# A change to a kernel

A Trainium2 kernel in Tile. Each change is traced through the code before it is run; then its result is given, and at the end why.

## The inputs

From the reference program:

~~~python
D_MODEL = 1024
BATCH = 1
SEQ = 256
DEPTH = 1
CHUNK = 64
Q_BLOCK = 2 * CHUNK
HEAD_DIM = 64
CONV_CH = 256
CONV_W = 3
SB_HEADS = 6
FOX_HEADS = 6
SB_DIM = SB_HEADS * HEAD_DIM
FOX_DIM = FOX_HEADS * HEAD_DIM
D_MIX = CONV_CH + SB_DIM + FOX_DIM
D_IN = 3 * CONV_CH + 3 * SB_DIM + 3 * FOX_DIM + FOX_HEADS
N_MOD = 6
N_EXPERTS = 32
TOP_K = 4
D_EXPERT = D_MODEL
SWIGLU_ALPHA = 1.702
SWIGLU_LIMIT = 7.0
EPS = 1e-6
kernel_name = 'hybrid_conv_stickbreak_fox_moe_adaln'
_drawn_inputs = setup_inputs
def setup_inputs(seed: int = 0) -> dict:
    key = jax.random.key(seed)
    ks = jax.random.split(key, 24)
    nrm = jax.random.normal
    f32 = jnp.float32
    L, D, E = DEPTH, D_MODEL, N_EXPERTS
    return {
        'x': nrm(ks[0], (BATCH, SEQ, D), f32),
        'c': nrm(ks[1], (BATCH, D), f32),
        'norm1_g': 1.0 + 0.05 * nrm(ks[2], (L, D), f32),
        'w_ada': 0.5 * D ** -0.5 * nrm(ks[3], (L, D, N_MOD * D), f32),
        'b_ada': 0.02 * nrm(ks[4], (L, N_MOD * D), f32),
        'w_in': D ** -0.5 * nrm(ks[5], (L, D, D_IN), f32),
        'conv_w': CONV_W ** -0.5 * nrm(ks[6], (L, CONV_W, CONV_CH), f32),
        'sb_q_g': 1.0 + 0.05 * nrm(ks[7], (L, HEAD_DIM), f32),
        'sb_k_g': 1.0 + 0.05 * nrm(ks[8], (L, HEAD_DIM), f32),
        'fox_q_g': 1.0 + 0.05 * nrm(ks[9], (L, HEAD_DIM), f32),
        'fox_k_g': 1.0 + 0.05 * nrm(ks[10], (L, HEAD_DIM), f32),
        'fox_f_b': 2.0 + 0.5 * nrm(ks[11], (L, FOX_HEADS), f32),
        'out_norm_g': 1.0 + 0.05 * nrm(ks[12], (L, D_MIX), f32),
        'w_out': D_MIX ** -0.5 * nrm(ks[13], (L, D_MIX, D), f32),
        'norm2_g': 1.0 + 0.05 * nrm(ks[14], (L, D), f32),
        'router_w': D ** -0.5 * nrm(ks[15], (L, D, E), f32),
        'router_b': 0.01 * nrm(ks[16], (L, E), f32),
        'w_mlp1': D ** -0.5 * nrm(ks[17], (L, E, D, 2 * D_EXPERT), f32),
        'b_mlp1': 0.01 * nrm(ks[18], (L, E, 2 * D_EXPERT), f32),
        'w_mlp2': D_EXPERT ** -0.5 * nrm(ks[19], (L, E, D_EXPERT, D), f32),
        'b_mlp2': 0.01 * nrm(ks[20], (L, E, D), f32),
    }
def setup_inputs(seed=0):
    import zlib
    import numpy as np
    out = dict(_drawn_inputs(seed))
    spreads = {}
    factors = {'sb_q_g': 5.896,
     'sb_k_g': 6.644,
     'fox_q_g': 6.262,
     'fox_k_g': 5.046,
     'router_b': 3.484,
     'b_mlp1': 28.214,
     'b_mlp2': 34.867}
    for name, (base, spread) in spreads.items():
        noise = np.random.default_rng([zlib.crc32(name.encode()), seed]).standard_normal(out[name].shape)
        drawn = base * np.exp(spread * noise) if base else spread * noise
        out[name] = __import__('jax').numpy.asarray(drawn.astype(out[name].dtype))
    for name, factor in factors.items():
        out[name] = (out[name] * factor).astype(out[name].dtype)
    return out
~~~

## The kernel

This version passes the check below.

~~~python
from contextlib import ExitStack, nullcontext
import concourse.bass as bass
import concourse.tile as tile
from concourse import mybir
from concourse.masks import make_identity
from concourse._compat import with_exitstack
F32 = mybir.dt.float32
F32R = mybir.dt.float32r
BF16 = mybir.dt.bfloat16
I32 = mybir.dt.int32
U32 = mybir.dt.uint32
AF = mybir.ActivationFunctionType
ALU = mybir.AluOpType
AX = mybir.AxisListType
PSUM = bass.MemoryType.PSUM
P = 128
D = 1024
KD = D // P
S = 256
NT = S // P
NE = 32
TOPK = 4
HD = 64
EPS = 1e-6
BIG = -1.0e30
CH = 2048
KINDS = {"l": 5, "h": 8, "x": 2, "c": 3}
RING = "xcclhhhhhhcxhhllll"
CAP = 64
MORE = ((64, 32), (96, 64), (160, 64), (224, 32))
C_C, C_N1, C_N2, C_ON, C_CW, C_G = 0, 8, 16, 24, 32, 38
C_FB, C_RB, C_BC = 42, 48, 80
NP1 = 128
NB = 3 * D
def bcast(ap, n):
    return ap.rearrange("p (a o) -> p a o", o=1).to_broadcast([ap.shape[0], ap.shape[1], n])
@with_exitstack
def trunk(ctx: ExitStack, tc: tile.TileContext, x_d, p1_d, p2_d, be_d, ada_d, win_d, wout_d, w1_d, w2_d, out_d):
    nc = tc.nc
    const = ctx.enter_context(tc.tile_pool(name="const", bufs=1))
    ring = ctx.enter_context(tc.tile_pool(name="ring", bufs=2))
    tmp = ctx.enter_context(tc.tile_pool(name="tmp", bufs=2))
    sm = ctx.enter_context(tc.tile_pool(name="sm", bufs=2))
    psA = ctx.enter_context(tc.tile_pool(name="psA", bufs=2, space=PSUM))
    psB = ctx.enter_context(tc.tile_pool(name="psB", bufs=2, space=PSUM))
    def big(kind, name):
        return ring.tile([P, CH], F32, tag=kind, bufs=KINDS[kind], name=name)
    def t4(name):
        return tmp.tile([P, 1536], F32, tag="t4", bufs=1, name=name)
    def t2k(name, dtype=F32):
        return tmp.tile([P, 512], dtype, tag="t2", name=name)
    def t4o(name):
        return tmp.tile([P, 1024], F32, tag="o", name=name)
    def t1k(name):
        return sm.tile([P, 256], F32, tag="aT", bufs=4, name=name)
    def pa(name):
        return psA.tile([P, 2, 512], F32, tag="A", name=name)
    def pj(name):
        return psB.tile([P, 512], F32, tag="J", name=name)
    def pb(name):
        return psB.tile([P, 512], F32, tag="B", name=name)
    last = []
    def mm(out, lhsT, rhs, start, stop):
        last[:] = [nc.tensor.matmul(out, lhsT, rhs, start=start, stop=stop, skip_group_check=True).ins]
    def turn(out, in_):
        last[:] = [nc.tensor.transpose(out, in_, ident).ins]
    def queue(*stages):
        for stage in stages:
            with tc.issue_after(last[0]) if last else nullcontext():
                stage()
    def mm3(out, lhsT, rhs, start, stop):
        for i, j in ((0, 0), (0, 1), (1, 0)):
            mm(out, lhsT[i].bitcast(F32R), rhs[j].bitcast(F32R), start and i + j == 0, stop and i == 1)
    def load(src, name, p=P):
        t = big("l", name)[0:p, 0:src.shape[1]]
        nc.sync.dma_start(t, src)
        return t
    def split(t, name):
        hi, lo = big("h", f"{name}h"), big("h", f"{name}l")
        for i in range(2):
            cs = slice(i * CH // 2, (i + 1) * CH // 2)
            nc.scalar.copy(hi[:, cs].bitcast(F32R), t[:, cs])
            nc.vector.tensor_tensor(lo[:, cs].bitcast(F32R), t[:, cs], hi[:, cs], op=ALU.subtract)
        return hi, lo
    def view(pair, pattern, **kw):
        return tuple(t.rearrange(pattern, **kw) for t in pair)
    nc.scalar.preload_act_table_set("natural_log_exp_and_others")
    p1 = const.tile([P, NP1], F32, name="p1")
    nc.scalar.dma_start(p1, p1_d)
    xr = const.tile([P, NT, D], F32, name="xr")
    nc.sync.dma_start(xr, x_d.rearrange("(t p) d -> p t d", p=P))
    fw, ba, rw = (t1k(n) for n in ("fw", "ba", "rw"))
    ident = const.tile([P, P], F32, name="ident")
    make_identity(nc, ident)
    ident3 = const.tile([3 * NE, NE], BF16, name="ident3")
    for i in range(3):
        r = slice(i * NE, (i + 1) * NE)
        nc.vector.tensor_copy(ident3[r, :], ident[r, r])
    one = const.tile([P, 1], F32, name="one")
    nc.vector.memset(one, 1.0)
    masks = big("c", "masks").rearrange("p (n c) -> p n c", c=P)
    nones, LT, NGE, zero, BD = (masks[:, i, :] for i in range(5))
    ONGT = masks[:, 5:7, :]
    NSB = masks[:, 7:10, :]
    NFX = masks[:, 10:13, :]
    ones = ONGT[:, 0, :]
    nc.vector.memset(ones, 1.0)
    nc.vector.memset(nones, -1.0)
    nc.vector.memset(zero, 0.0)
    def keep(out, src, fill, sign, op):
        nc.gpsimd.affine_select(out=out, in_=src, compare_op=op, fill=fill, base=0,
                                pattern=[[-sign, P]], channel_multiplier=sign)
    LE = const.tile([P, P], F32, name="LE")
    keep(LE, ones, 0.0, -1, ALU.is_ge)
    keep(LT, ones, 0.0, -1, ALU.is_gt)
    keep(NGE, nones, 0.0, 1, ALU.is_ge)
    keep(ONGT[:, 1, :], ones, 0.0, 1, ALU.is_gt)
    GT = ONGT[:, 1, :]
    for t, sign, op in ((NSB, -1, ALU.is_gt), (NFX, 1, ALU.is_ge)):
        nc.vector.memset(t[:, 1, :], 0.0)
        for b in (0, 2):
            keep(t[:, b, :], zero, BIG, sign, op)
    nc.vector.memset(BD, 0.0)
    nc.vector.memset(BD[0:64, 0:64], 1.0)
    nc.vector.memset(BD[64:128, 64:128], 1.0)
    SEL = const.tile([P, 1], F32, name="SEL")
    nc.vector.memset(SEL, 0.0)
    for j in range(4):
        nc.vector.memset(SEL[32 * j:32 * j + 1, :], 1.0)
    SELE = const.tile([P, NE], F32, name="SELE")
    for j in range(4):
        r = slice(32 * j, 32 * j + 32)
        nc.vector.tensor_copy(SELE[r, :], ident[r, r])
    SEL6 = SELE[:, 0:6]
    slots = const.tile([P, CAP + 32], F32, name="slots")
    iote = const.tile([P, NE], F32, name="iote")
    for t, base in ((slots, 1), (iote, 0)):
        n = t.shape[1]
        ints = t2k(f"iota{base}", I32)[:, 0:n]
        nc.gpsimd.iota(ints, pattern=[[1, n]], base=base, channel_multiplier=0)
        nc.vector.tensor_copy(t, ints)
    epsc = const.tile([P, 1], F32, name="epsc")
    nc.vector.memset(epsc, EPS)
    def rsqrt_mean(out, in_, n):
        nc.scalar.activation(out, in_, AF.Ln, scale=1.0 / n, bias=epsc)
        nc.scalar.activation(out, out, AF.Exp, scale=-0.5)
    hT2 = tuple(big("c", f"hT{i}").rearrange("p (k s) -> p k s", k=KD) for i in "hl")
    ada, win, wout, raw = {}, {}, {}, {}
    order = "a0 a4 w0 a1 a5 w6 a2 a6 a3 a7 p0 w1 w7 p1 p2 w2 w3 a8 a12 w4 a9 a16 w5 a10 a13 w8 a11 a17 b0 w9 a14 a18 w10 b1 a20 a15 w11 a19 a21 a22 a23 o0 o1 o2 o3"
    for name in order.split():
        kind, c = name[0], int(name[1:])
        if kind == "p":
            nc.sync.dma_start((fw, ba, rw)[c], p2_d[c])
        elif kind == "b":
            raw[c] = load(be_d[:, 2 * D * c:min(NB, 2 * D * c + 2 * D)], name, 3 * NE)
        else:
            tiles, src = {"a": (ada, ada_d), "w": (win, win_d), "o": (wout, wout_d)}[kind]
            tiles[c] = load(src[c], name)
    parts = {}
    silu = const.tile([P, KD], F32, name="silu")
    nc.scalar.activation(silu, p1[:, C_C:C_C + KD], AF.Exp, scale=-1.0)
    nc.vector.tensor_scalar(silu, silu, 1.0, None, op0=ALU.add)
    nc.vector.reciprocal(silu, silu)
    nc.vector.tensor_mul(silu, silu, p1[:, C_C:C_C + KD])
    def ada_pe(c, ps):
        w = ada[c].rearrange("p (k n) -> p k n", k=KD)
        for h in range(2):
            for j in range(4):
                k = 2 * j + h
                mm(ps[32 * j:32 * j + 32, :], silu[:, k:k + 1].to_broadcast([P, 32]), w[:, k, :], h == 0, h == 1)
    def ada_dve(c):
        w = ada[c].rearrange("p (k n) -> p k n", k=KD)
        part = sm.tile([P, 256], F32, tag="partp", bufs=3, name=f"part{c}")
        nc.vector.tensor_scalar(part, w[:, 0], silu[:, 0:1], None, op0=ALU.mult)
        for k in range(1, KD):
            nc.vector.scalar_tensor_tensor(part, w[:, k], silu[:, k:k + 1], part, op0=ALU.mult, op1=ALU.add)
        return part
    def ada_cols(m, c, cols, gain, ps, parts, add):
        for i, part in enumerate(parts):
            for j in range(2):
                mm(ps[:, 2 * i + j:2 * i + j + 1], part[:, j * P:(j + 1) * P], add, True, True)
        cs = slice(2 * c, 2 * c + 2)
        bias = p1[:, C_BC + 8 * m:C_BC + 8 * m + 16].rearrange("p (m k) -> p m k", m=2)
        nc.vector.tensor_tensor(cols[:, :, cs], ps.rearrange("p (m k) -> p m k", m=2), bias[:, :, cs], op=ALU.add)
        nc.vector.scalar_tensor_tensor(cols[:, 1, cs], cols[:, 1, cs], 1.0, p1[:, gain + 2 * c:gain + 2 * c + 2],
                                       op0=ALU.add, op1=ALU.mult)
    xn = big("x", "xn").rearrange("p (t d) -> p t d", t=NT)
    hT = big("x", "hT").rearrange("p (k s) -> p k s", k=KD)
    for t in range(NT):
        ss = sm.tile([P, 1], F32, tag="ss", name=f"n1ss{t}")
        nc.scalar.activation(t4(f"n1j{t}")[:, 0:D], xr[:, t, :], AF.Square, accum_out=ss)
        rsqrt_mean(ss, ss, D)
        nc.vector.tensor_scalar(xn[:, t, :], xr[:, t, :], ss, None, op0=ALU.mult)
    ts1 = const.tile([P, 2, KD], F32, name="ts1")
    t1, s1 = ts1[:, 0, :], ts1[:, 1, :]
    turned1 = {}
    def turn1(c):
        turned1[c] = pb(f"hTps{c}").rearrange("p (k s) -> p k s", k=2)
        for i in range(2):
            for t in range(NT):
                k = 2 * c + i
                turn(turned1[c][:, i, t * P:(t + 1) * P], xn[:, t, k * P:(k + 1) * P])
    def ada1(c):
        parts[c] = pa(f"adaps{c}"), t2k(f"part{c}").rearrange("p (m n) -> p m n", m=2)
        ps, part = parts[c]
        for m in range(2):
            ada_pe(4 * m + c, ps[:, m, 0:256])
        nc.scalar.copy(part, ps[:, :, 0:256])
    def modulated1(c):
        ps, part = parts.pop(c)
        ada_cols(0, c, ts1, C_N1, ps[:, 0, 256:260], (part[:, 0, :], part[:, 1, :]), SEL)
        for i in range(2):
            k = 2 * c + i
            tr = turned1[c][:, i, :]
            nc.vector.tensor_scalar(hT[:, k, :], tr, s1[:, k:k + 1], t1[:, k:k + 1], op0=ALU.mult, op1=ALU.add)
            nc.scalar.copy(hT2[0][:, k, :].bitcast(F32R), hT[:, k, :])
            nc.vector.tensor_tensor(hT2[1][:, k, :].bitcast(F32R), hT[:, k, :], hT2[0][:, k, :], op=ALU.subtract)
    gains = const.tile([P, 4], F32, name="gains")
    nc.vector.tensor_copy(gains, p1[:, C_G:C_G + 4])
    for j in (0, 2):
        nc.vector.tensor_scalar(gains[:, j:j + 1], p1[:, C_G + j:C_G + j + 1], HD ** -0.5, None, op0=ALU.mult)
    class Proj:
        def __init__(self, c, ps=None):
            self.c, self.ps = c, pj(f"pr{c}") if ps is None else ps
            self.w = view(split(win[c], f"win{c}"), "p (k n) -> p k n", k=KD)
            self.k = 0
        def steps(self, n=KD):
            a, b = (hT2, self.w) if 6 <= self.c <= 8 else (self.w, hT2)
            for k in range(self.k, self.k + n):
                for j in range(2):
                    mm3(self.ps[:, j * S:(j + 1) * S], [x[:, k, j * P:(j + 1) * P] for x in a], [x[:, k, :] for x in b],
                        k == 0 and j == 0, k == KD - 1)
            self.k += n
            return self.ps
    def proj(c):
        return Proj(c).steps()
    def v_cols(ps, c):
        at = (c - 6) * S
        nc.scalar.copy(v[:, :, at:at + S], ps.rearrange("p (t n) -> p t n", t=NT))
    def qk_norm(ps, i):
        sq = t2k(f"qksq{i}")
        nc.scalar.activation(sq, ps, AF.Square)
        ps2 = pb(f"qkss{i}")
        mm(ps2, BD, sq, True, True)
        rsqrt_mean(sq, ps2, HD)
        mixer, pair = i // 3, i % 3
        for j in range(2):
            nc.vector.scalar_tensor_tensor(qk[mixer][:, 2 * pair + j, :], ps[:, j * S:(j + 1) * S],
                                           gains[:, 2 * mixer + j:2 * mixer + j + 1],
                                           sq[:, j * S:(j + 1) * S], op0=ALU.mult, op1=ALU.mult)
    def two(t):
        return t[:, 0:768].rearrange("p (h s) -> p h s", h=2), t[:, 1024:1792].rearrange("p (h s) -> p h s", h=2)
    def sb_scores(pair):
        q, k = qk[0][:, 2 * pair, :], qk[0][:, 2 * pair + 1, :]
        ps = pa(f"sb{pair}")
        for blk in range(2):
            for j in range(2):
                r = slice(64 * j, 64 * j + 64)
                if blk == 0:
                    mm(ps[:, j, 0:256], k[r, 0:P], q[r, :], True, False)
                else:
                    mm(ps[:, j, 256:384], k[r, P:S], q[r, P:S], False, True)
        z = ps[:, :, 0:384]
        e, r = two(big("h", f"sbt{pair}"))
        nc.scalar.activation(e, z, AF.Abs)
        nc.scalar.activation(e, e, AF.Exp, scale=-1.0)
        nc.scalar.activation(e, e, AF.Ln, bias=1.0)
        nc.vector.scalar_tensor_tensor(r, z, 0.0, e, op0=ALU.max, op1=ALU.add)
        for b in (0, 2):
            blk_ = r[:, :, b * P:(b + 1) * P]
            nc.vector.tensor_mul(blk_, blk_, LT.rearrange("p (o s) -> p o s", o=1).to_broadcast([P, 2, P]))
        return ps, e, r
    def sb_weights(ps, e, r):
        for j in range(2):
            mm(ps[:, j, 0:384], NGE, r[:, j, :], False, False)
            mm(ps[:, j, P:S], nones, r[:, j, 256:384], False, True)
        for j in range(2):
            nc.vector.tensor_tensor(e[:, j, :], ps[:, j, 0:384], NSB.rearrange("p b s -> p (b s)"), op=ALU.add)
        nc.scalar.activation(e, e, AF.Exp)
        return e
    def values(w, chunk):
        ps = pb(f"pv{chunk}")
        head = 2 * (chunk - 2)
        for t in range(NT):
            for j in range(2):
                o = ps[64 * j:64 * j + 64, 0:256] if t == 0 else ps[64 * j:64 * j + 64, P:S]
                rhs = w[:, j, 0:256] if t == 0 else w[:, j, 256:384]
                mm(o, v[:, t, (head + j) * HD:(head + j + 1) * HD], rhs, t == 0, t == 1)
        sq = t4o(f"hn{chunk}")
        nc.scalar.copy(sq[:, 512:512 + S], ps[:, 0:S])
        nc.scalar.activation(sq[:, 0:S], sq[:, 512:512 + S], AF.Square)
        return sq
    def head_norm(sq, chunk):
        ps = pb(f"hnps{chunk}")
        mm(ps[:, 0:S], BD, sq[:, 0:S], True, True)
        rsqrt_mean(sq[:, 256:256 + S], ps[:, 0:S], HD)
        nc.vector.scalar_tensor_tensor(yT[:, chunk, :], sq[:, 512:512 + S], p1[:, C_ON + chunk:C_ON + chunk + 1],
                                       sq[:, 256:256 + S], op0=ALU.mult, op1=ALU.mult)
    logf = const.tile([P, NT, 6], F32, name="logf")
    def forget_gate():
        ps = pb("flog")
        for h in range(2):
            for j in range(4):
                k = 2 * j + h
                mm(ps[32 * j:32 * j + 32, :S], fw[:, 32 * k:32 * k + 32], hT[:, k, :], h == 0, h == 1)
        part = sm.tile([P, 256], F32, tag="part", name="flogp")
        nc.scalar.copy(part, ps[:, :S])
        ps = pb("flogt")
        for t in range(NT):
            mm(ps[:, 8 * t:8 * t + 6], part[:, t * P:(t + 1) * P], SEL6, True, True)
        f = sm.tile([P, NT, 6], F32, tag="f", name="f")
        g = sm.tile([P, NT, 6], F32, tag="f", name="g")
        nc.vector.tensor_tensor(f, ps[:, 0:16].rearrange("p (t n) -> p t n", t=NT)[:, :, 0:6],
                                p1[:, C_FB:C_FB + 6].rearrange("p (o n) -> p o n", o=1).to_broadcast([P, NT, 6]),
                                op=ALU.add)
        nc.scalar.activation(g, f, AF.Abs)
        nc.scalar.activation(g, g, AF.Exp, scale=-1.0)
        nc.scalar.activation(g, g, AF.Ln, bias=1.0)
        nc.vector.scalar_tensor_tensor(logf, f, 0.0, g, op0=ALU.min, op1=ALU.subtract)
    def fox_scores(pair):
        q, k = qk[1][:, 2 * pair, :], qk[1][:, 2 * pair + 1, :]
        tt = big("h", f"fxt{pair}")
        fa = tt[:, 0:512].rearrange("p (j t s) -> p j t s", j=2, t=2)
        w = tt[:, 1024:1792].rearrange("p (h s) -> p h s", h=2)
        for j in range(2):
            for t in range(NT):
                nc.vector.tensor_scalar(fa[:, j, t, :], LE, logf[:, t, 2 * pair + j:2 * pair + j + 1], None, op0=ALU.mult)
        ps = pa(f"fx{pair}")
        for blk in range(2):
            for j in range(2):
                r = slice(64 * j, 64 * j + 64)
                if blk == 0:
                    mm(ps[:, j, 0:P], q[r, 0:P], k[r, 0:P], True, False)
                else:
                    mm(ps[:, j, P:384], q[r, P:S], k[r, :], False, False)
        for j in range(2):
            h = 2 * pair + j
            mm(ps[:, j, 0:P], fa[:, j, 0, :], GT, False, False)
            mm(ps[:, j, P:S], logf[:, 0, h:h + 1].to_broadcast([P, P]), GT, False, False)
            mm(ps[:, j, P:384], fa[:, j, 1, :], ONGT.rearrange("p b s -> p (b s)"), False, True)
        st = sm.tile([P, 2, 3, 2], F32, tag="st", name=f"st{pair}")
        for j in range(2):
            nc.vector.tensor_tensor(w[:, j, :], ps[:, j, 0:384], NFX.rearrange("p b s -> p (b s)"), op=ALU.add)
            for b, cols in ((0, slice(0, P)), (1, slice(P, 384))):
                nc.vector.tensor_reduce(st[:, j, 0, b:b + 1], w[:, j, cols], axis=AX.X, op=ALU.max)
            nc.vector.tensor_scalar(st[:, j, 0, :], st[:, j, 0, :], -1.0, None, op0=ALU.mult)
            for b, cols in ((0, slice(0, P)), (1, slice(P, 384))):
                nc.scalar.activation(w[:, j, cols], w[:, j, cols], AF.Exp, bias=st[:, j, 0, b:b + 1],
                                     accum_out=st[:, j, 1, b:b + 1])
            nc.vector.reciprocal(st[:, j, 2, :], st[:, j, 1, :])
            for b, cols in ((0, slice(0, P)), (1, slice(P, 384))):
                nc.vector.tensor_scalar(w[:, j, cols], w[:, j, cols], st[:, j, 2, b:b + 1], None, op0=ALU.mult)
        return tt, w
    def fox_weights(tt, w, pair):
        ps = pa(f"fxT{pair}")
        wT = tt[:, 0:768].rearrange("p (h s) -> p h s", h=2)
        for j in range(2):
            for b in range(3):
                turn(ps[:, j, b * P:(b + 1) * P], w[:, j, b * P:(b + 1) * P])
        nc.scalar.copy(wT, ps[:, :, 0:384])
        return wT
    def conv_taps(ps, b):
        tt = t4o(f"cvt{b}")
        nc.scalar.copy(tt[:, 0:S], ps[:, 0:S])
        vp = tt[:, 256:256 + S + 2]
        nc.vector.memset(vp[:, 0:2], 0.0)
        nc.vector.tensor_mul(vp[:, 2:], tt[:, 0:S], ps[:, S:2 * S])
        cw = p1[:, C_CW + 3 * b:C_CW + 3 * b + 3]
        y = sm.tile([P, S], F32, tag="part", name=f"cy{b}")
        nc.vector.tensor_scalar(y, vp[:, 0:S], cw[:, 0:1], None, op0=ALU.mult)
        nc.vector.scalar_tensor_tensor(y, vp[:, 1:S + 1], cw[:, 1:2], y, op0=ALU.mult, op1=ALU.add)
        nc.vector.scalar_tensor_tensor(y, vp[:, 2:S + 2], cw[:, 2:3], y, op0=ALU.mult, op1=ALU.add)
        return y
    def conv_out(ps, y, b):
        sq = t4o(f"hn{b}")
        nc.vector.tensor_mul(sq[:, 512:512 + S], y, ps[:, b * S:(b + 1) * S])
        nc.scalar.activation(sq[:, 0:S], sq[:, 512:512 + S], AF.Square)
        return sq
    g1 = sm.tile([P, D], F32, tag="xg", bufs=1, name="g1")
    g2 = const.tile([P, 512], F32, name="g2")
    g2q = const.tile([P, 256], F32, name="g2q")
    ts2 = const.tile([P, 2, KD], F32, name="ts2")
    t2, s2 = ts2[:, 0, :], ts2[:, 1, :]
    def rows(m, c):
        ps = pb(f"adaps{m}{c}")[:, 0:256]
        ada_pe(4 * m + c, ps)
        if m == 5 and c == 0:
            parts[m] = t4("part5")
        parts[m, c] = parts[m][:, 256 * c:256 * c + 256] if m == 5 else sm.tile([P, 256], F32, tag="part", name=f"part{m}{c}")
        nc.scalar.copy(parts[m, c], ps)
    def gate_row(m, c):
        ps = pb(f"row{m}{c}")[:, 0:256]
        row = c if m == 2 else 4 + c
        mm(ps, SEL.to_broadcast([P, P]), parts.pop((m, c)), True, False)
        mm(ps, ident[:, row:row + 1].to_broadcast([P, P]), ba, False, True)
        if m == 2:
            nc.scalar.copy(g1[:, 256 * c:256 * c + 256], ps)
        else:
            r = slice(0, 64) if c < 2 else slice(64, 128)
            nc.scalar.copy(g2[r, 256 * (c % 2):256 * (c % 2) + 256], ps[r, :])
            nc.scalar.copy(g2q[32 * c:32 * c + 32, :], ps[32 * c:32 * c + 32, :])
    def cols2(m, c):
        parts[m, c] = ada_dve(4 * m + c)
    def mod2(c):
        ada_cols(3, c, ts2, C_N2, pb(f"ac2{c}")[:, 0:4], [parts.pop((m, c)) for m in (3, 4)], one)
    ops = {}
    def out_proj(t, ks, first=False, last=False, ns=(0, 1)):
        if t not in ops:
            ops[t] = pa(f"op{t}")
        ps = ops[t]
        for i, k in enumerate(ks):
            for n in ns:
                mm(ps[:, n, :], yT[:, k, t * P:(t + 1) * P], wout[k // 2][:, k % 2 * D + n * 512:k % 2 * D + (n + 1) * 512],
                   first and i == 0, last and i == len(ks) - 1)
    be = const.tile([3 * NE, NB], BF16, name="be")
    def biases(i):
        r = raw[i]
        cs = slice(2 * D * i, 2 * D * i + r.shape[1])
        nc.scalar.copy(be[:, cs], r)
        for p in (2 * NE, NE):
            nc.vector.tensor_tensor(r[0:p], r[0:p], be[0:p, cs], op=ALU.subtract)
            nc.scalar.copy(be[0:p, cs], r[0:p])
    two_ps = pa("pr17")
    early = {}
    def begin(c, ps=None):
        early[c] = Proj(c, ps)
    def steps(c, n=KD):
        early[c].steps(n - early[c].k)
    queue(lambda: turn1(0),
          lambda: ada1(0),
          lambda: begin(0),
          lambda: turn1(1),
          lambda: modulated1(0),
          lambda: ada1(1),
          lambda: modulated1(1),
          lambda: begin(6),
          lambda: steps(0, 4),
          lambda: turn1(2),
          lambda: ada1(2),
          lambda: turn1(3),
          lambda: steps(6, 4),
          lambda: modulated1(2),
          lambda: ada1(3),
          lambda: steps(0, 6),
          lambda: modulated1(3),
          lambda: steps(6, 6),
          lambda: begin(1, two_ps[:, 0, :]),
          lambda: steps(1, 6),
          lambda: steps(0),
          lambda: steps(6),
          lambda: steps(1),
          lambda: begin(7, two_ps[:, 1, :]),
          lambda: steps(7))
    qk = [big(k, n).rearrange("p (i s) -> p i s", s=S) for k, n in (("x", "qkSB"), ("h", "qkFX"))]
    v = big("x", "v").rearrange("p (t n) -> p t n", t=NT)
    yT = big("h", "yT").rearrange("p (k s) -> p k s", k=KD)
    for t in (qk[1], yT):
        nc.vector.tensor_copy(t[:, 0, 0:1], one)
    forget_gate()
    qk_norm(early[0].ps, 0)
    v_cols(early[6].ps, 6)
    qk_norm(early[1].ps, 1)
    v_cols(early[7].ps, 7)
    a2 = proj(2)
    s0 = sb_scores(0)
    rows(2, 0)
    cols2(3, 0)
    a3 = proj(3)
    s1_ = sb_scores(1)
    qk_norm(a2, 2)
    gate_row(2, 0)
    rows(2, 1)
    w0 = sb_weights(*s0)
    cols2(4, 0)
    a4 = proj(4)
    qk_norm(a3, 3)
    d0 = values(w0, 2)
    gate_row(2, 1)
    rows(2, 2)
    mod2(0)
    w1 = sb_weights(*s1_)
    s2_ = sb_scores(2)
    cols2(3, 1)
    a5 = proj(5)
    head_norm(d0, 2)
    qk_norm(a4, 4)
    d1 = values(w1, 3)
    f0 = fox_scores(0)
    gate_row(2, 2)
    rows(2, 3)
    w2 = sb_weights(*s2_)
    cols2(4, 1)
    a8 = proj(8)
    head_norm(d1, 3)
    qk_norm(a5, 5)
    v_cols(a8, 8)
    d2 = values(w2, 4)
    gate_row(2, 3)
    mod2(1)
    f1 = fox_scores(1)
    x0 = fox_weights(*f0, 0)
    cols2(3, 2)
    a9 = proj(9)
    head_norm(d2, 4)
    d3 = values(x0, 5)
    y0 = conv_taps(a9, 0)
    f2 = fox_scores(2)
    x1 = fox_weights(*f1, 1)
    cols2(4, 2)
    biases(0)
    rows(5, 0)
    a10 = proj(10)
    head_norm(d3, 5)
    d4 = values(x1, 6)
    y1 = conv_taps(a10, 1)
    mod2(2)
    rows(5, 1)
    x2 = fox_weights(*f2, 2)
    cols2(3, 3)
    biases(1)
    a11 = proj(11)
    head_norm(d4, 6)
    d5 = values(x2, 7)
    rows(5, 2)
    d6 = conv_out(a11, y0, 0)
    cols2(4, 3)
    out_proj(0, (2, 3), first=True)
    head_norm(d5, 7)
    head_norm(d6, 0)
    rows(5, 3)
    d7 = conv_out(a11, y1, 1)
    out_proj(0, (4, 5))
    head_norm(d7, 1)
    mod2(3)
    out_proj(0, (6, 7, 0, 1), last=True)
    xn2 = const.tile([P, NT, D], F32, name="xn2")
    lg = const.tile([P, NT, NE], F32, name="lg")
    top = const.tile([P, NT, 8], F32, name="top")
    idx = const.tile([P, NT, 8], U32, name="idx")
    idf = const.tile([P, NT, 8], F32, name="idf")
    tw = const.tile([P, NT, 8], F32, name="tw")
    rs = const.tile([P, NT, 3], F32, name="rs")
    mask = const.tile([P, NT, NE], F32, name="mask")
    gate = const.tile([P, NT, NE], F32, name="gate")
    ss2 = const.tile([P, NT, 2], F32, name="ss2")
    def residual(t, n):
        cs = slice(512 * n, 512 * n + 512)
        y = t2k(f"n2j{t}{n}")
        nc.vector.tensor_mul(y, ops[t][:, n, :], g1[:, cs])
        nc.vector.tensor_add(xr[:, t, cs], xr[:, t, cs], y)
        nc.scalar.activation(y, xr[:, t, cs], AF.Square, accum_out=ss2[:, t, n:n + 1])
    rstd2 = const.tile([P, NT], F32, name="rstd2")
    def norm2(t):
        r = rstd2[:, t:t + 1]
        nc.vector.tensor_add(r, ss2[:, t, 0:1], ss2[:, t, 1:2])
        rsqrt_mean(r, r, D)
        nc.scalar.activation(xn2[:, t, 0:512], xr[:, t, 0:512], AF.Copy, scale=r)
        nc.vector.tensor_scalar(xn2[:, t, 512:D], xr[:, t, 512:D], r, None, op0=ALU.mult)
    h2T = {}
    def turned2(t):
        h2T[t] = t4o(f"h2T{t}").rearrange("p (k s) -> p k s", k=KD)
        for b in range(2):
            ps = pb(f"h2ps{t}{b}")
            for i in range(4):
                k = 4 * b + i
                turn(ps[:, i * P:(i + 1) * P], xr[:, t, k * P:(k + 1) * P])
            o = h2T[t][:, 4 * b:4 * b + 4, :]
            ps = ps.rearrange("p (k s) -> p k s", k=4)
            if b:
                nc.vector.tensor_copy(o, ps)
            else:
                nc.scalar.copy(o, ps)
    def route(t):
        ps = pb(f"lg{t}")
        for h in range(2):
            for j in range(4):
                k = 4 * h + j
                mm(ps[32 * j:32 * j + 32, 0:P], rw[:, NE * k:NE * (k + 1)], h2T[t][:, k, :], h == 0, h == 1)
        part = sm.tile([P, 256], F32, tag="part", name=f"lgp{t}")
        nc.scalar.copy(part[:, 0:P], ps[:, 0:P])
        ps = pb(f"lgt{t}")
        mm(ps[:, 0:NE], part[:, 0:P], SELE, True, True)
        nc.vector.scalar_tensor_tensor(lg[:, t, :], ps[:, 0:NE], rstd2[:, t:t + 1], rc, op0=ALU.mult, op1=ALU.add)
        nc.vector.max(top[:, t, :], lg[:, t, :])
        nc.vector.max_index(idx[:, t, :], top[:, t, :], lg[:, t, :])
        nc.vector.tensor_copy(idf[:, t, :], idx[:, t, :])
        for i in range(TOPK):
            which = idf[:, t, i:i + 1]
            if i == 0:
                nc.vector.tensor_scalar(mask[:, t, :], iote, which, None, op0=ALU.is_equal)
            else:
                nc.vector.scalar_tensor_tensor(mask[:, t, :], iote, which, mask[:, t, :], op0=ALU.is_equal, op1=ALU.add)
    def gates(t):
        nc.vector.tensor_scalar(rs[:, t, 0:1], top[:, t, 0:1], -1.0, None, op0=ALU.mult)
        nc.scalar.activation(tw[:, t, 0:TOPK], top[:, t, 0:TOPK], AF.Exp, bias=rs[:, t, 0:1],
                             accum_out=rs[:, t, 1:2])
        nc.vector.reciprocal(rs[:, t, 2:3], rs[:, t, 1:2])
        nc.vector.tensor_scalar(tw[:, t, 0:TOPK], tw[:, t, 0:TOPK], rs[:, t, 2:3], None, op0=ALU.mult)
        for i in range(TOPK):
            which = idf[:, t, i:i + 1]
            w = tw[:, t, i:i + 1]
            if i == 0:
                nc.vector.tensor_scalar(gate[:, t, :], iote, which, w, op0=ALU.is_equal, op1=ALU.mult)
            else:
                gi = sm.tile([P, NE], F32, tag="gi", name=f"gi{t}{i}")
                nc.vector.tensor_scalar(gi, iote, which, w, op0=ALU.is_equal, op1=ALU.mult)
                nc.vector.tensor_add(gate[:, t, :], gate[:, t, :], gi)
    rc = const.tile([P, NE], F32, name="rc")
    ps = pb("rc")
    for k in range(KD):
        mm(ps[:, 0:NE], t2[:, k:k + 1].to_broadcast([P, P]), rw[:, NE * k:NE * (k + 1)], k == 0, k == KD - 1)
    nc.vector.tensor_tensor(rc, ps[:, 0:NE], p1[:, C_RB:C_RB + NE], op=ALU.add)
    rwk = rw.rearrange("p (k n) -> p k n", k=KD)
    nc.vector.tensor_tensor(rwk, rwk, bcast(s2, NE), op=ALU.mult)
    for n in range(2):
        residual(0, n)
    pos = const.tile([P, NT, NE], F32, name="pos")
    def place(t):
        ps = pb(f"pos{t}")[:, 0:NE]
        if t:
            mm(ps, one.to_broadcast([P, P]), mask[:, 0, :], True, False)
        mm(ps, LE, mask[:, t, :], t == 0, True)
        nc.vector.tensor_tensor(pos[:, t, :], ps, mask[:, t, :], op=ALU.mult)
    def onehot(oh, base, m, es, pos):
        at = slots[:, base:base + m].rearrange("p (o c) -> p o c", o=1).to_broadcast([P, len(es), m])
        nc.vector.tensor_tensor(oh, at, bcast(pos[:, es[0]:es[0] + len(es)], m), op=ALU.is_equal)
    def gather(ps, oh, t, w):
        for k in range(KD):
            mm(ps[:, k * w:(k + 1) * w], xn2[:, t, k * P:(k + 1) * P], oh.rearrange("p e c -> p (e c)"),
               t == 0 and k * w % 512 == 0, t == NT - 1)
    def modulated2(xg, ps, w):
        for k in range(KD):
            o = xg[:, k].rearrange("p e c -> p (e c)")
            if k % 2:
                nc.vector.tensor_scalar(o, ps[:, k * w:(k + 1) * w], s2[:, k:k + 1], t2[:, k:k + 1],
                                        op0=ALU.mult, op1=ALU.add)
            else:
                nc.scalar.activation(o, ps[:, k * w:(k + 1) * w], AF.Identity, scale=s2[:, k:k + 1], bias=t2[:, k:k + 1])
    def slots_first(sc, og, name):
        ps = pb(f"og{name}")
        for t in range(NT):
            turn(ps[:, t * P:(t + 1) * P], og[:, t].rearrange("p e c -> p (e c)"))
        nc.scalar.copy(sc, ps[:, 0:S])
    ready = {}
    class Prepare:
        def __init__(self, e):
            self.e = e
            self.oh = sm.tile([P, NT, 2, CAP], F32, tag="part", name=f"oh{e}")
            self.ps = pa(f"xg{e}").rearrange("p b m -> p (b m)")
        def half(self, t):
            onehot(self.oh[:, t], 0, CAP, [self.e, self.e + 1], pos[:, t])
            gather(self.ps, self.oh[:, t], t, 2 * CAP)
        def rest(self):
            e = self.e
            xg = sm.tile([P, KD, 2, CAP], F32, tag="xg", bufs=1, name=f"xg{e}")
            modulated2(xg, self.ps, 2 * CAP)
            og = sm.tile([P, NT, 2, CAP], F32, tag="partp", bufs=3, name=f"og{e}")
            ox = sm.tile([P, NT, 2, 32], F32, tag="ox", name=f"ox{e}")
            sc = sm.tile([P, S], F32, tag="sc", name=f"sc{e}")
            for t in range(NT):
                if e == 0:
                    gates(t)
                onehot(ox[:, t], CAP, 32, [e, e + 1], pos[:, t])
                nc.vector.tensor_tensor(og[:, t], self.oh[:, t], bcast(gate[:, t, e:e + 2], CAP), op=ALU.mult)
            slots_first(sc, og, e)
            for i in range(2):
                ready[e + i] = xg[:, :, i, :], sc, ox[:, :, i, :]
    def prepare(e):
        p = Prepare(e)
        for t in range(NT):
            p.half(t)
        p.rest()
    out_proj(1, range(KD), True, True, (0,))
    turned2(0)
    norm2(0)
    residual(1, 0)
    out_proj(1, range(0, 4), True, False, (1,))
    route(0)
    out_proj(1, range(4, KD), False, True, (1,))
    residual(1, 1)
    place(0)
    p0 = Prepare(0)
    turned2(1)
    p0.half(0)
    norm2(1)
    route(1)
    for c in range(4):
        gate_row(5, c)
    place(1)
    p0.half(1)
    ps = pb("cnt")
    for t in range(NT):
        mm(ps[0:1, 0:NE], one, mask[:, t, :], t == 0, t == NT - 1)
    cnt = const.tile([1, NE], I32, name="cnt")
    p0.rest()
    nc.vector.tensor_copy(cnt, ps[0:1, 0:NE])
    w1s, w2s = {}, {}
    todo = [(e, i) for e in range(NE) for i in range(12)]
    def prefetch(n):
        for _ in range(min(n, len(todo))):
            e, i = todo.pop(0)
            t = big(RING[(12 * e + i) % len(RING)], f"we{e}_{i}")
            nc.sync.dma_start(t, w1_d[e, i] if i < 8 else w2_d[e, i - 8])
            (w1s if i < 8 else w2s).setdefault(e, []).append(t)
    prefetch(len(RING))
    def inner(x, m):
        c = P // m // 2
        return x.rearrange("p (h s c n) -> p h c s n", h=2, s=2, c=c), c
    def first(u, e, G, xg, m, name, a=None):
        n = 512 * m // P
        jobs = [(ident3[:, e:e + 1].to_broadcast([3 * NE, m]), be[:, G * D:(G + 1) * D])]
        for k in range(KD):
            jobs.append((xg[:, k], w1s[e][4 * G + k // 2][:, k % 2 * D:(k % 2 + 1) * D]))
        for i, (lhsT, w) in enumerate(jobs):
            w, c = inner(w, m)
            for q in range(P // m):
                mm(u[m * q:m * q + m, 0:2 * n].rearrange("p (s n) -> p s n", s=2), lhsT, w[:, q // c, q % c],
                   i == 0, i == KD)
        t = t2k(f"sw{name}")
        gl, sg = t[:, 0:n], t[:, n:2 * n]
        if a is None:
            a = sm.tile([P, 256], F32, tag="partp", bufs=3, name=f"a{name}")
        ln = a[:, 0:n]
        nc.vector.tensor_scalar(gl, u[:, 0:n], 7.0, None, op0=ALU.min)
        nc.scalar.activation(sg, gl, AF.Sigmoid, scale=1.702)
        nc.vector.tensor_scalar(ln, u[:, n:2 * n], 7.0, -7.0, op0=ALU.min, op1=ALU.max)
        nc.vector.scalar_tensor_tensor(ln, ln, 1.0, gl, op0=ALU.add, op1=ALU.mult)
        nc.vector.tensor_mul(ln, ln, sg)
        return ln
    def turned(ln, m, aT, name):
        n = 512 * m // P
        ps = pb(f"aT{name}")
        for j in range(n // P):
            turn(ps[:, j * P:(j + 1) * P], ln[:, j * P:(j + 1) * P])
        nc.scalar.copy(aT.rearrange("p j s -> p (j s)"), ps[:, 0:n])
    def second(ps, e, G, aT, m):
        n = D * m // P
        jobs = [] if G else [(ident3[:, e:e + 1].to_broadcast([3 * NE, m]), be[:, 2 * D:3 * D])]
        k = 4 * G
        for q in range(P // m):
            for j in range(n // 2 // P):
                jobs.append((aT[:, j, m * q:m * q + m], w2s[e][k // 2][:, k % 2 * D:(k % 2 + 1) * D]))
                k += 1
        for i, (lhsT, w) in enumerate(jobs):
            for q in range(P // m):
                mm(ps[m * q:m * q + m, 0:n], lhsT, w[:, q * n:(q + 1) * n], G == 0 and i == 0, G == 1 and i == len(jobs) - 1)
    def scatter(o, sc, name):
        for t in range(NT):
            y = pa(f"y{name}_{t}")
            for h in range(2):
                mm(y[:, h, :], sc[:, t * P:(t + 1) * P], o[:, h * 512:h * 512 + 512], True, True)
            nc.vector.tensor_add(xr[:, t, :], xr[:, t, :], y.rearrange("p h m -> p (h m)"))
    def gather32(xg, oh, name):
        ps = pb(f"xg{name}")[:, 0:256]
        for t in range(NT):
            x = xn2[:, t, :].rearrange("p (k q i) -> p q k i", k=KD, q=4)
            for q in range(4):
                mm(ps[32 * q:32 * q + 32, :].rearrange("p (k i) -> p k i", k=KD), oh[:, t], x[:, q], t == 0, t == 1)
        nc.vector.transpose(xg.rearrange("p k c -> p (k c)"), ps)
        nc.vector.tensor_tensor(xg, xg, bcast(s2, 32), op=ALU.mult)
        nc.vector.tensor_tensor(xg, xg, bcast(t2, 32), op=ALU.add)
    def more(e, base, m):
        name = f"{e}_{base}"
        n, c = D * m // P, P // m
        ov = t4(f"ov{name}")
        a, sc = ov[:, 0:256], ov[:, 256:512]
        xg = ov[:, 512:512 + KD * m].rearrange("p (k c) -> p k c", k=KD)
        aT = ov[:, 1024:1024 + KD * m].rearrange("p (g j s) -> p g j s", g=2, s=P)
        og = ov[:, 1024:1280].rearrange("p (t e c) -> p t e c", t=NT, e=c)
        if base == CAP:
            oh = ready[e][2]
        else:
            oh = ov[:, 0:NT * m].rearrange("p (t e c) -> p t e c", t=NT, e=1)
            past = sm.tile([P, NT, 1], F32, tag="past", bufs=1, name=f"past{name}")
            nc.vector.tensor_scalar(past, pos[:, :, e:e + 1], float(base), None, op0=ALU.subtract)
            for t in range(NT):
                onehot(oh[:, t], 0, m, [0], past[:, t])
            oh = oh[:, :, 0, :]
        if m == 32:
            gather32(xg, oh, name)
        else:
            ps = pa(f"xg{name}").rearrange("p b m -> p (b m)")
            for t in range(NT):
                gather(ps, oh[:, t].rearrange("p (e c) -> p e c", e=1), t, m)
            modulated2(xg.rearrange("p k (e c) -> p k e c", e=1), ps, m)
        for t in range(NT):
            nc.vector.tensor_scalar(og[:, t], oh[:, t:t + 1, :].to_broadcast([P, c, m]), gate[:, t, e:e + 1], None, op0=ALU.mult)
        slots_first(sc, og, name)
        us = pa(f"u{name}")
        for G in range(2):
            turned(first(us[:, G, :], e, G, xg, m, f"{name}_{G}", a), m, aT[:, G], f"{name}_{G}")
        ps = pa(f"o{name}")[:, 0, :]
        for G in range(2):
            second(ps, e, G, aT[:, G], m)
        o = ov[:, 512:512 + n]
        nc.vector.tensor_mul(o, ps[:, 0:n], g2 if c == 2 else g2q)
        for t in range(NT):
            for i in range(c // 2):
                y = pa(f"y{name}_{t}{i}")
                for h in range(2):
                    r = slice(m * (2 * i + h), m * (2 * i + h) + m)
                    mm(y[:, h, 0:n], sc[r, t * P:(t + 1) * P], o[r, :], True, True)
                x = xr[:, t, 2 * i * n:2 * (i + 1) * n].rearrange("p (h n) -> p h n", h=2)
                nc.vector.tensor_add(x, x, y[:, :, 0:n])
    def if_more(n_e, e, blocks=MORE):
        with tc.If(n_e > blocks[0][0]):
            more(e, *blocks[0])
            if blocks[1:]:
                if_more(n_e, e, blocks[1:])
    late = None
    for e in range(NE):
        if e:
            prefetch(4)
        xg, sc, _ = ready[e]
        aT = [sm.tile([P, 2, P], F32, tag="aT", bufs=4, name=f"aT{e}_{G}") for G in range(2)]
        with tc.issue_after(last[0]) if e else nullcontext():
            a = first(pj(f"u{e}_0"), e, 0, xg, CAP, f"{e}_0")
        if late:
            scatter(*late)
        turned(a, CAP, aT[0], f"{e}_0")
        a = first(pj(f"u{e}_1"), e, 1, xg, CAP, f"{e}_1")
        if e % 2 and e + 1 < NE:
            prepare(e + 1)
        ps = pj(f"o{e}")
        if e:
            second(ps, e, 0, aT[0], CAP)
        n_e = nc.values_load(cnt[0:1, e:e + 1], min_val=0, max_val=S)
        if_more(n_e, e)
        if e == 0:
            second(ps, e, 0, aT[0], CAP)
        prefetch(8)
        turned(a, CAP, aT[1], f"{e}_1")
        second(ps, e, 1, aT[1], CAP)
        if e % 2 == 0:
            o = t4o(f"o{e}")
        for h in range(2):
            r = slice(64 * h, 64 * h + 64)
            nc.vector.tensor_mul(o[64 * (e % 2):64 * (e % 2) + 64, 512 * h:512 * h + 512], ps[r, :], g2[r, :])
        late = (o, sc, str(e)) if e % 2 else None
        del w1s[e], w2s[e]
    scatter(*late)
    nc.sync.dma_start(out_d.rearrange("(t p) d -> p t d", p=P), xr)
def _layout(inp):
    import numpy as np
    f = {k: np.asarray(v) for k, v in inp.items()}
    def cols(v, n=P):
        return v.reshape(-1, n).T
    def rows(v, n):
        return np.broadcast_to(v.reshape(1, -1), (P, n))
    def pad(v):
        return np.concatenate([v, np.zeros((P - v.shape[0], v.shape[1]), np.float32)], 0)
    w_in = f["w_in"][0]
    twice = lambda v: np.concatenate([v, v]).reshape(P, 1)
    fw = np.concatenate([w_in[:, 3072:], np.zeros((D, 26), np.float32)], axis=1)
    fw = fw.reshape(KD, P, 32).transpose(1, 0, 2).reshape(P, KD * 32)
    p1 = np.concatenate([
        cols(f["c"][0]), cols(f["norm1_g"][0]), cols(f["norm2_g"][0]), cols(f["out_norm_g"][0]),
        f["conv_w"][0].reshape(3, 2, P).transpose(2, 1, 0).reshape(P, 6),
        twice(f["sb_q_g"][0]), twice(f["sb_k_g"][0]), twice(f["fox_q_g"][0]), twice(f["fox_k_g"][0]),
        rows(f["fox_f_b"][0], 6), rows(f["router_b"][0], NE),
        cols(f["b_ada"][0]),
    ], axis=1)
    b1 = f["b_mlp1"][0].reshape(NE, 4, 256, 2).transpose(0, 1, 3, 2).reshape(NE, 2 * D)
    be = np.concatenate([np.concatenate([b1, f["b_mlp2"][0]], axis=1)] * 3)
    rw = f["router_w"][0].reshape(KD, P, NE).transpose(1, 0, 2).reshape(P, KD * NE)
    ba = pad(f["b_ada"][0].reshape(6, 4, 256)[2::3].reshape(8, 256))
    w1 = f["w_mlp1"][0].reshape(NE, KD // 2, 2, P, 2, 2, 256, 2)
    w1 = w1.transpose(0, 4, 1, 3, 2, 5, 7, 6).reshape(NE, 8, P, CH)
    pick = []
    for m in range(2):
        q0 = 768 + m * 1152
        for pr in range(3):
            pick += [(q0 + 128 * pr, 128), (q0 + 384 + 128 * pr, 128)]
    pick += [(768 + 768, 384), (1920 + 768, 384)]
    pick += [(256, 128), (512, 128), (384, 128), (640, 128), (0, 256)]
    win = np.concatenate([w_in[:, a:a + n] for a, n in pick], axis=1)
    def blocks(w, n):
        return w.reshape(KD, P, -1, n).transpose(2, 1, 0, 3).reshape(-1, P, KD * n)
    return {
        "x": f["x"][0], "p1": p1, "p2": np.stack([fw, ba, rw]), "be": be,
        "ada": blocks(f["w_ada"][0], 256), "win": blocks(win, 256),
        "wout": f["w_out"][0].reshape(4, 2, P, D).transpose(0, 2, 1, 3).reshape(4, P, CH),
        "w1": w1,
        "w2": f["w_mlp2"][0].reshape(NE, 4, 2, P, D).transpose(0, 1, 3, 2, 4).reshape(NE, 4, P, CH),
    }
def kernel(**inputs):
    import numpy as np
    import concourse.bacc as bacc
    from concourse.bass_utils import run_bass_kernel_spmd
    arrays = {f"in_{k}": np.ascontiguousarray(v) for k, v in _layout(inputs).items()}
    nc = bacc.Bacc("TRN2", target_bir_lowering=False, num_devices=1)
    args = [nc.dram_tensor(k, v.shape, mybir.dt.from_np(v.dtype), kind="ExternalInput").ap() for k, v in arrays.items()]
    args.append(nc.dram_tensor("out", (S, D), F32, kind="ExternalOutput").ap())
    with tile.TileContext(nc) as tc:
        trunk(tc, *args)
    r = run_bass_kernel_spmd(nc, [arrays], core_ids=[0])
    return r.results[0]["out"].reshape(1, S, D)
~~~

## The check

Each version is built for the chip and then run in the instruction-level simulator with its race detector on. The run must end, and the outputs must be finite and agree with the reference within bounds. A version can fail by a data race, a semaphore race, a deadlock, NaN or inf, wrong values, a read of memory that it has not written, or a refusal by the build. The simulator fills memory that was never written with NaN and refuses most reads of bytes that still belong to an earlier tile. Tile gives a tile its slot at its first write; tiles of one tag take their slots in the order in which the code first writes them, while other ready work may be reordered; a deadlock over slots is found when the kernel is built.

## Change 1, to the kernel above

~~~diff
--- before.py
+++ after.py
@@ -25,7 +25,7 @@
 BIG = -1.0e30
 CH = 2048
 KINDS = {"l": 5, "h": 8, "x": 2, "c": 3}
-RING = "xcclhhhhhhcxhhllll"
+RING = "llccchhhhhhxhhlllx"
 CAP = 64
 MORE = ((64, 32), (96, 64), (160, 64), (224, 32))
 C_C, C_N1, C_N2, C_ON, C_CW, C_G = 0, 8, 16, 24, 32, 38
@@ -71,8 +71,8 @@
     def mm3(out, lhsT, rhs, start, stop):
         for i, j in ((0, 0), (0, 1), (1, 0)):
             mm(out, lhsT[i].bitcast(F32R), rhs[j].bitcast(F32R), start and i + j == 0, stop and i == 1)
-    def load(src, name, p=P):
-        t = big("l", name)[0:p, 0:src.shape[1]]
+    def load(src, name, p=P, kind="l"):
+        t = big(kind, name)[0:p, 0:src.shape[1]]
         nc.sync.dma_start(t, src)
         return t
     def split(t, name):
@@ -145,8 +145,12 @@
         nc.scalar.activation(out, in_, AF.Ln, scale=1.0 / n, bias=epsc)
         nc.scalar.activation(out, out, AF.Exp, scale=-0.5)
     hT2 = tuple(big("c", f"hT{i}").rearrange("p (k s) -> p k s", k=KD) for i in "hl")
+    xn = big("x", "xn").rearrange("p (t d) -> p t d", t=NT)
+    hT = big("x", "hT").rearrange("p (k s) -> p k s", k=KD)
+    qkSB = big("x", "qkSB")
+    v = big("x", "v").rearrange("p (t n) -> p t n", t=NT)
     ada, win, wout, raw = {}, {}, {}, {}
-    order = "a0 a4 w0 a1 a5 w6 a2 a6 a3 a7 p0 w1 w7 p1 p2 w2 w3 a8 a12 w4 a9 a16 w5 a10 a13 w8 a11 a17 b0 w9 a14 a18 w10 b1 a20 a15 w11 a19 a21 a22 a23 o0 o1 o2 o3"
+    order = "a0 a4 w0 a1 a5 w6 a2 a6 a3 a7 p0 w1 w7 p1 p2 w2 w3 a8 a12 w4 a9 a16 w5 a10 a13 w8 a11 a17 b0 w9 a14 a18 w10 b1 a20 a15 w11 a19 a21 a22 a23 o1 o2 o3"
     for name in order.split():
         kind, c = name[0], int(name[1:])
         if kind == "p":
@@ -184,8 +188,6 @@
         nc.vector.tensor_tensor(cols[:, :, cs], ps.rearrange("p (m k) -> p m k", m=2), bias[:, :, cs], op=ALU.add)
         nc.vector.scalar_tensor_tensor(cols[:, 1, cs], cols[:, 1, cs], 1.0, p1[:, gain + 2 * c:gain + 2 * c + 2],
                                        op0=ALU.add, op1=ALU.mult)
-    xn = big("x", "xn").rearrange("p (t d) -> p t d", t=NT)
-    hT = big("x", "hT").rearrange("p (k s) -> p k s", k=KD)
     for t in range(NT):
         ss = sm.tile([P, 1], F32, tag="ss", name=f"n1ss{t}")
         nc.scalar.activation(t4(f"n1j{t}")[:, 0:D], xr[:, t, :], AF.Square, accum_out=ss)
@@ -451,8 +453,7 @@
           lambda: steps(1),
           lambda: begin(7, two_ps[:, 1, :]),
           lambda: steps(7))
-    qk = [big(k, n).rearrange("p (i s) -> p i s", s=S) for k, n in (("x", "qkSB"), ("h", "qkFX"))]
-    v = big("x", "v").rearrange("p (t n) -> p t n", t=NT)
+    qk = [t.rearrange("p (i s) -> p i s", s=S) for t in (qkSB, big("h", "qkFX"))]
     yT = big("h", "yT").rearrange("p (k s) -> p k s", k=KD)
     for t in (qk[1], yT):
         nc.vector.tensor_copy(t[:, 0, 0:1], one)
@@ -461,6 +462,7 @@
     v_cols(early[6].ps, 6)
     qk_norm(early[1].ps, 1)
     v_cols(early[7].ps, 7)
+    wout[0] = load(wout_d[0], "o0", kind="x")
     a2 = proj(2)
     s0 = sb_scores(0)
     rows(2, 0)
~~~

### Trace

1. The hunks, in order.
- `RING` becomes `"llccchhhhhhxhhlllx"`: tags l, c, h, x of pool `ring`.
- `load` gains `kind="l"` and allocates `big(kind, name)`.
- `xn`, `hT`, `qkSB`, `v` get their `big("x", ...)` calls before the load loop; `o0` leaves `order`.
- The old `xn`/`hT` calls are removed.
- `qk` is built from `qkSB` and `big("h", "qkFX")`; the old `v` line is removed.
- `wout[0] = load(wout_d[0], "o0", kind="x")` is added after `v_cols(early[7].ps, 7)`.

2. Ring counts. Old string: x2, c3, l5, h8, in 18 letters. New: l at 0, 1, 14, 15, 16 (5); c at 2, 3, 4 (3); h at 5–10, 12, 13 (8); x at 11, 17 (2). These equal `KINDS`, so slots and bytes do not change. Since each tag has as many letters as slots, tile n+18 comes as many tiles of its tag after tile n as that tag has slots.

3. Do the moved tile() calls hand four x tiles to two slots at once? A slot is given at the first write, not at the call. First writes run: `xn` (norm-1 `tensor_scalar`), `hT` (`modulated1(0)`), `qkSB` (`qk_norm(early[0].ps, 0)`), `v` (`v_cols(early[6].ps, 6)`), then `o0`. That order matches the calls and the previous version. `xn` is last read by `turn1(3)`, before `qk_norm`; `hT` is last read by `forget_gate()`, traced before `v_cols`. Neither slot wait points forward to its own consumer.

4. Names. `xn` and `hT` are used by the norm loop and closures after the new definitions. `qkSB` and `v` are not rebound in between; comprehension variables are local. `qk[0]` still views [128, 8, 256], `qk[1]` is still the h tile followed by `yT`, so h order is unchanged. Columns 0–5 of `qk[0]` are written by `qk_norm` 0, 1, 2 before the `sb_scores` that read them; `v` gets columns 0–767 from chunks 6, 7, 8.

5. Can `o0` wait in a circle? It needs `qkSB` or `v` released. `qkSB` is last read in `sb_scores(2)`, needing `a2 = proj(2)`, whose `w2` load is traced earlier in `order`. `sb_scores` and its producers need nothing from `wout[0]`. The first reader of `o0` is `out_proj(0, (6, 7, 0, 1), last=True)`; `(2, 3)` and `(4, 5)` use `wout[1]` and `wout[2]`. The load lies behind `o3` in trace order, and even if strictly queued there, `o3` waits only for readers of the l tiles ahead of `o1` (five back, `a19`, read by `cols2(4, 3)`, among them), all ahead of that reader. No cycle.

6. Does the load overwrite live `qkSB` data? Its slot comes from the tile release, which depends on every accessor, including those traced after the load; the `order` loads rest on the same rule with five slots. The shape is [128, 2048] F32 on both sides, and `out_proj` reads columns 0–2047, all written. TensorE reads it from SBUF as before.

7. l tiles 0, 1 take the two slots that tiles ahead of `o1` leave; 14, 15, 16 follow `o1`, `o2`, `o3`. c tiles 2–4 follow `masks` and the two `hT2` tiles; the last uses are `head_norm(d7, 1)` and `proj(11)`. x tile 11 takes the slot `v` leaves after `values(x2, 7)`, tile 17 the one `o0` leaves after `out_proj(1, ...)`. h tiles wait at latest for `yT`, released by the same call. All these reads are traced before `prefetch(len(RING))`.

8. Steady state. In e=0, `prefetch(8)` writes tiles 18–25 over 0–7, the w1 tiles of expert 0; `first` and `if_more` have read them above that line. In e=1, `prefetch(4)` writes 26–29 over 8–11, last read in `second(ps, e, 0, ...)` and `second(ps, e, 1, ...)` of e=0. For e=16, before `if_more` 18+192=210 tiles are requested; it needs up to 203, and 209 replaces 191, expert 15's last. For e=31 `todo` runs out at 384, covered by `min`. No load needed inside an `If` waits on work after it.

9. Does the tag change mix up contents? `w1s`/`w2s` append by `(e, i)`, independent of letter, so values stay put.

10. Weighing. No fault was found. The riskiest access is the `o0` DMA into an x slot traced before `sb_scores` reads `qkSB`; the release on all accessors closes it, and the slot chain is acyclic by step 5. The forecast is that the version passes.

Verdict before the run: it passes the check (chance of passing: 87 in 100).

### Result

The version passed the check.

## Why change 1 passed

A near version deadlocked:

~~~text
DeadlockException: Deadlock detected!
Tile hT_142 (needed by I-303, InstTensorScalarPtr from kernel.py::217) is waiting for a slot of tag 'x' of pool 'ring' (bufs=2); all of that tag's slots are held by o0_210, xn_141.
Tile qkFX_623 (needed by I-625, InstTensorCopy from kernel.py::459) is waiting for a slot of tag 'h' of pool 'ring' (bufs=8); all of that tag's slots are held by win0h_286, win0l_287, win1h_491, win1l_492, win6h_341, win6l_342, win7h_569, win7l_570.
Tile w3_174 (needed by I-175, InstDMACopy from kernel.py::76) is waiting for a slot of tag 'l' of pool 'ring' (bufs=5); all of that tag's slots are held by a2_157, a3_161, a6_159, a7_163, w2_172.
[cut]
~~~

From that version to this one:

~~~diff
--- before.py
+++ after.py
@@ -151,5 +151,5 @@
     v = big("x", "v").rearrange("p (t n) -> p t n", t=NT)
     ada, win, wout, raw = {}, {}, {}, {}
-    order = "a0 a4 w0 a1 a5 w6 a2 a6 a3 a7 p0 w1 w7 p1 p2 w2 w3 a8 a12 w4 a9 a16 w5 a10 a13 w8 a11 a17 b0 w9 a14 a18 w10 b1 o0 a20 a15 w11 a19 a21 a22 a23 o1 o2 o3"
+    order = "a0 a4 w0 a1 a5 w6 a2 a6 a3 a7 p0 w1 w7 p1 p2 w2 w3 a8 a12 w4 a9 a16 w5 a10 a13 w8 a11 a17 b0 w9 a14 a18 w10 b1 a20 a15 w11 a19 a21 a22 a23 o1 o2 o3"
     for name in order.split():
         kind, c = name[0], int(name[1:])
@@ -160,5 +160,5 @@
         else:
             tiles, src = {"a": (ada, ada_d), "w": (win, win_d), "o": (wout, wout_d)}[kind]
-            tiles[c] = load(src[c], name, kind="x" if name == "o0" else "l")
+            tiles[c] = load(src[c], name)
     parts = {}
     silu = const.tile([P, KD], F32, name="silu")
@@ -463,4 +463,5 @@
     qk_norm(early[1].ps, 1)
     v_cols(early[7].ps, 7)
+    wout[0] = load(wout_d[0], "o0", kind="x")
     a2 = proj(2)
     s0 = sb_scores(0)
~~~

The fragile place is the two-slot tag `x`, which `o0` now shares with `xn`, `hT`, `qkSB` and `v`. The rule, as the check states it, is that a slot is taken at a tile's first write, in the order the code writes them.

The near version kept `o0` in `order` with `kind="x"`. Its DMA is then traced before the norm loop writes `xn` and before `modulated1` writes `hT`. The message shows `o0_210` and `xn_141` holding both slots while `hT_142` waits. `o0` is read only in `out_proj(0, (6, 7, 0, 1), last=True)` and `out_proj(1, ...)`, and `yT` depends on projections of `hT`. `xn` also cannot finish: its later `turn1` calls likely sit behind the stalled PE stages. The l and h waits in the message are likely downstream: `a2`, `a3`, `a6`, `a7` and the `win` halves have readers that come with or after `hT`.

Here `wout[0] = load(wout_d[0], "o0", kind="x")` stands after `v_cols(early[7].ps, 7)`, so the first writes run `xn`, `hT`, `qkSB`, `v`, `o0`. `o0` then waits for `qkSB` or `v`, whose last readers `sb_scores(2)` and `values(x2, 7)` need nothing from `wout[0]`.

On a chip. No chip run of this version is shown, and a pass in the simulator leaves that open.

The trace in hindsight. The forecast was right. Step 3 (first-write order) and step 5 (no circle through `o0`) decided it.

One false detail is in step 5: "five back, `a19`, read by `cols2(4, 3)`". The tail of `order` is `a19 a21 a22 a23 o1 o2 o3`, so five before `o3` is `a21`, read by `rows(5, 1)`. All l tiles ahead of `o1` are read before `out_proj(0, (6, 7, 0, 1), last=True)`, so the conclusion stands.

Step 8 also puts the end of `todo` one expert late: 18+8+12·29=374 tiles are requested by the end of e=29 and 378 after `prefetch(4)` of e=30, so `prefetch(8)` of e=30 takes the last 6 of 384 and e=31 requests none; `min` covers it all the same. In step 7, `o0` and `yT` are not released by the same call: `o0` is last read in `out_proj(1, range(0, 4), True, False, (1,))` and `yT` in `out_proj(1, range(4, KD), False, True, (1,))`, both traced before `prefetch(len(RING))`.

These counts hold: `RING` is 5 l, 3 c, 8 h and 2 x; at e=16 there are 18+128+64=210 requests, against a need of up to 203. The pass settles, for the build and simulator, the slot chain and the reuse of `qkSB` or `v` by `o0`. No step rests on left-out lines.

To carry over. When a weight load is moved onto a tag with few slots, list that tag's first writes in code order and check that each waiting tile's slot is freed by readers that do not depend on the waiting tile.
